# Final-norm output stage of the last MLP: deferred work queue drained one item per matmul chain, output tiles staged in the weight-load buffers, square sums moved to VectorE, output stores split over two DMA queues

A Trainium2 kernel in Tile, reviewed for correctness before it was run.

## The reference

~~~python
import math
import jax, jax.numpy as jnp
from jax import lax
import numpy as np
D_MODEL = 1024
BATCH = 1
SEQ = 1024
DEPTH = 2
GRID_W = 64
N_HEADS = 16
N_KV_HEADS = 4
HEAD_DIM = D_MODEL // N_HEADS
GROUP = N_HEADS // N_KV_HEADS
Q_BLOCK = 128
ROPE_THETA = 10000.0
ATTN_QKV = N_HEADS * HEAD_DIM + 2 * N_KV_HEADS * HEAD_DIM
GLA_HEADS = 4
GLA_DK = D_MODEL // 2 // GLA_HEADS
GLA_DV = D_MODEL // GLA_HEADS
GLA_QK = GLA_HEADS * GLA_DK
GLA_V = GLA_HEADS * GLA_DV
GATE_RANK = 16
GATE_TAU = 16.0
GLA_CHUNK = 64
GLA_IN = 2 * GLA_QK + 2 * GLA_V + 2 * GATE_RANK
D_FF = 4 * D_MODEL
N_MIXERS = 2
N_ATTN = (DEPTH + 1) // 2
N_GLA = DEPTH // 2
EPS = 1e-6
kernel_name = 'hybrid_gqa_axialrope_bigla_sqrelu'
def rmsnorm(x, g):
    x32 = x.astype(jnp.float32)
    y = x32 * lax.rsqrt(jnp.mean(x32 * x32, axis=-1, keepdims=True) + EPS)
    return (y * g.astype(jnp.float32)).astype(x.dtype)
def rope_angles(pos, dim):
    inv = ROPE_THETA ** (-jnp.arange(0, dim, 2, dtype=jnp.float32) / dim)
    ang = pos.astype(jnp.float32)[:, None] * inv[None, :]
    return jnp.cos(ang), jnp.sin(ang)
def apply_rot(x, cos, sin):
    half = x.shape[-1] // 2
    x32 = x.astype(jnp.float32)
    x1, x2 = x32[..., :half], x32[..., half:]
    c = cos[None, :, None, :]
    s = sin[None, :, None, :]
    return jnp.concatenate([x1 * c - x2 * s, x2 * c + x1 * s], axis=-1).astype(x.dtype)
def axial_rope(x, rope):
    cr, sr, cc, sc = rope
    half = HEAD_DIM // 2
    return jnp.concatenate([apply_rot(x[..., :half], cr, sr), apply_rot(x[..., half:], cc, sc)], axis=-1)
def attention_mixer(h, w_qkv, q_g, k_g, w_o, rope):
    B, S, _ = h.shape
    qkv = h @ w_qkv
    q, k, v = jnp.split(qkv, [N_HEADS * HEAD_DIM, (N_HEADS + N_KV_HEADS) * HEAD_DIM], axis=-1)
    q = rmsnorm(q.reshape(B, S, N_HEADS, HEAD_DIM), q_g)
    k = rmsnorm(k.reshape(B, S, N_KV_HEADS, HEAD_DIM), k_g)
    v = v.reshape(B, S, N_KV_HEADS, HEAD_DIM)
    q = axial_rope(q, rope)
    k = axial_rope(k, rope)
    n_blk = S // Q_BLOCK
    qb = jnp.moveaxis(q.reshape(B, n_blk, Q_BLOCK, N_KV_HEADS, GROUP, HEAD_DIM), 1, 0)
    scale = 1.0 / math.sqrt(HEAD_DIM)
    def block(qblk):
        s = jnp.einsum('bqhgd,bkhd->bhgqk', qblk, k, preferred_element_type=jnp.float32) * scale
        p = jax.nn.softmax(s, axis=-1).astype(v.dtype)
        return jnp.einsum('bhgqk,bkhd->bqhgd', p, v)
    o = lax.map(block, qb)
    o = jnp.moveaxis(o, 0, 1).reshape(B, S, N_HEADS * HEAD_DIM)
    return o @ w_o
def gla_chunked(q, k, v, logg):
    B, S, H, DK = q.shape
    DV = v.shape[-1]
    N = S // GLA_CHUNK
    to_c = lambda t: t.reshape(B, N, GLA_CHUNK, H, t.shape[-1]).transpose(0, 3, 1, 2, 4)
    q, k, v, logg = to_c(q), to_c(k), to_c(v), to_c(logg)
    b = jnp.cumsum(logg, axis=3)
    qe = q * jnp.exp(b)
    ke = k * jnp.exp(-b)
    mask = jnp.tril(jnp.ones((GLA_CHUNK, GLA_CHUNK), dtype=bool))
    a = jnp.einsum('bhncd,bhnjd->bhncj', qe, ke)
    a = jnp.where(mask, a, 0.0)
    o_intra = jnp.einsum('bhncj,bhnjv->bhncv', a, v)
    b_last = b[..., -1:, :]
    kd = k * jnp.exp(b_last - b)
    chunk_kv = jnp.einsum('bhncd,bhncv->bhndv', kd, v)
    decay = jnp.exp(b_last[..., 0, :])
    def step(state, inp):
        dec, ckv = inp
        return dec[..., None] * state + ckv, state
    init = jnp.zeros((B, H, DK, DV), jnp.float32)
    _, s_before = lax.scan(step, init, (jnp.moveaxis(decay, 2, 0), jnp.moveaxis(chunk_kv, 2, 0)))
    s_before = jnp.moveaxis(s_before, 0, 2)
    o = o_intra + jnp.einsum('bhncd,bhndv->bhncv', qe, s_before)
    return o.transpose(0, 2, 3, 1, 4).reshape(B, S, H, DV)
def gla_mixer(h, w_in, w_gate_up, b_gate, out_g, w_o):
    B, S, _ = h.shape
    f32 = jnp.float32
    proj = h @ w_in
    q, k, v, r, z = jnp.split(proj, [GLA_QK, 2 * GLA_QK, 2 * GLA_QK + GLA_V, 2 * GLA_QK + 2 * GLA_V], axis=-1)
    q = q.astype(f32).reshape(B, S, GLA_HEADS, GLA_DK) * (GLA_DK ** -0.5)
    k = k.astype(f32).reshape(B, S, GLA_HEADS, GLA_DK)
    v = v.astype(f32).reshape(B, S, GLA_HEADS, GLA_DV)
    z = z.astype(f32).reshape(B, S, 2, GATE_RANK)
    logit = jnp.einsum('bsir,ire->bsie', z, w_gate_up.astype(f32)) + b_gate.astype(f32)
    logg = (jax.nn.log_sigmoid(logit) / GATE_TAU).reshape(B, S, 2, GLA_HEADS, GLA_DK)
    o_f = gla_chunked(q, k, v, logg[:, :, 0])
    flip = lambda t: jnp.flip(t, axis=1)
    o_b = flip(gla_chunked(flip(q), flip(k), flip(v), flip(logg[:, :, 1])))
    o = rmsnorm(o_f + o_b, out_g).reshape(B, S, GLA_V)
    o = o * jax.nn.silu(r.astype(f32))
    return o.astype(h.dtype) @ w_o
def sq_relu_mlp(h, w_in, w_out):
    return jnp.square(jax.nn.relu(h @ w_in)) @ w_out
def setup_inputs(seed: int = 0) -> dict:
    key = jax.random.key(seed)
    ks = jax.random.split(key, 16)
    nrm = lambda k, shape, fan_in: jax.random.normal(k, shape, jnp.float32) * (fan_in ** -0.5)
    gain = lambda k, shape: 1.0 + 0.05 * jax.random.normal(k, shape, jnp.float32)
    return {
        'x': jax.random.normal(ks[0], (BATCH, SEQ, D_MODEL), jnp.float32),
        'norm_mix': gain(ks[1], (DEPTH, D_MODEL)),
        'norm_mlp': gain(ks[2], (DEPTH, D_MODEL)),
        'attn_w_qkv': nrm(ks[3], (N_ATTN, D_MODEL, ATTN_QKV), D_MODEL),
        'attn_q_norm': gain(ks[4], (N_ATTN, HEAD_DIM)),
        'attn_k_norm': gain(ks[5], (N_ATTN, HEAD_DIM)),
        'attn_w_o': nrm(ks[6], (N_ATTN, N_HEADS * HEAD_DIM, D_MODEL), N_HEADS * HEAD_DIM),
        'gla_w_in': nrm(ks[7], (N_GLA, D_MODEL, GLA_IN), D_MODEL),
        'gla_w_gate_up': nrm(ks[8], (N_GLA, 2, GATE_RANK, GLA_QK), GATE_RANK),
        'gla_b_gate': 0.1 * jax.random.normal(ks[9], (N_GLA, 2, GLA_QK), jnp.float32),
        'gla_out_norm': gain(ks[10], (N_GLA, GLA_DV)),
        'gla_w_o': nrm(ks[11], (N_GLA, GLA_V, D_MODEL), GLA_V),
        'mlp_w_in': nrm(ks[12], (DEPTH, D_MODEL, D_FF), D_MODEL),
        'mlp_w_out': nrm(ks[13], (DEPTH, D_FF, D_MODEL), D_FF),
        'final_norm': gain(ks[14], (D_MODEL,)),
    }
def reference(x, norm_mix, norm_mlp, attn_w_qkv, attn_q_norm, attn_k_norm, attn_w_o,
              gla_w_in, gla_w_gate_up, gla_b_gate, gla_out_norm, gla_w_o,
              mlp_w_in, mlp_w_out, final_norm):
    S = x.shape[1]
    rows = S // GRID_W
    row = jnp.repeat(jnp.arange(rows, dtype=jnp.int32), GRID_W)
    col = jnp.tile(jnp.arange(GRID_W, dtype=jnp.int32), rows)
    cr, sr = rope_angles(row, HEAD_DIM // 2)
    cc, sc = rope_angles(col, HEAD_DIM // 2)
    rope = (cr, sr, cc, sc)
    h = x
    for i in range(DEPTH):
        j = i // N_MIXERS
        hn = rmsnorm(h, norm_mix[i])
        if i % N_MIXERS == 0:
            h = h + attention_mixer(hn, attn_w_qkv[j], attn_q_norm[j], attn_k_norm[j], attn_w_o[j], rope)
        else:
            h = h + gla_mixer(hn, gla_w_in[j], gla_w_gate_up[j], gla_b_gate[j], gla_out_norm[j], gla_w_o[j])
        h = h + sq_relu_mlp(rmsnorm(h, norm_mlp[i]), mlp_w_in[i], mlp_w_out[i])
    return rmsnorm(h, final_norm)
_drawn_inputs = setup_inputs
def setup_inputs(seed=0):
    import zlib
    import numpy as np
    out = dict(_drawn_inputs(seed))
    spreads = {}
    factors = {'attn_q_norm': 8.0, 'attn_k_norm': 8.0, 'gla_b_gate': 3.001, 'gla_out_norm': 2.938}
    for name, (base, spread) in spreads.items():
        noise = np.random.default_rng([zlib.crc32(name.encode()), seed]).standard_normal(out[name].shape)
        drawn = base * np.exp(spread * noise) if base else spread * noise
        out[name] = __import__('jax').numpy.asarray(drawn.astype(out[name].dtype))
    for name, factor in factors.items():
        out[name] = (out[name] * factor).astype(out[name].dtype)
    return out
~~~

## The kernel before

This version passed the check below.

Parts that the change does not touch are left out, as marked.

~~~python
from contextlib import ExitStack
from functools import partial
from types import SimpleNamespace
import concourse.bass as bass
import concourse.tile as tile
from concourse import mybir
from concourse.masks import make_identity
F32 = mybir.dt.float32
F32R = mybir.dt.float32r
AF = mybir.ActivationFunctionType
ALU = mybir.AluOpType
AX = mybir.AxisListType
PSUM = bass.MemoryType.PSUM
DRAM = bass.MemoryType.DRAM
P = 128
D = 1024
S = 1024
KT = D // P
HN = S // 2
HALF = (slice(0, HN), slice(HN, S))
EPS = 1e-6
FF = 4096
NFT = FF // P
NPAIR = NFT // 2
NCH = S // P
LEAD = 22
LAG = 3
C_MIX0, C_MLP0, C_MIX1, C_MLP1, C_FIN, C_QA, C_QB, C_KA, C_KB, C_OUT, NCOL = 0, 8, 16, 24, 32, 40, 41, 42, 43, 44, 46
def trunk_kernel(tc, xT, wqk, wv, wo, win0, wout0, gqk, gv, gvz, gr, gate, gwo, win1, wout1, cols, rope, cmat, yT):
    nc = tc.nc
    def pool_of(stack, name, bufs=1, side=None):
        return stack.enter_context(tc.tile_pool(name=name, bufs=bufs, side=side, reuse_waits="tile"))
    with ExitStack() as top:
# ... lines 34 to 38 left out
        psum = top.enter_context(tc.tile_pool(name="psum", bufs=1, space=PSUM))
        dram = top.enter_context(tc.tile_pool(name="dram", bufs=1, space=DRAM))
        nc.scalar.preload_act_table_set("natural_log_exp_and_others")
        colt = const.tile([P, NCOL], F32, name="colt")
        nc.sync.dma_start(out=colt, in_=cols)
        gneg = const.tile([P, NCOL], F32, name="gneg")
        nc.vector.tensor_scalar_mul(gneg, colt, -0.5)
        ident = const.tile([P, P], F32, name="ident")
        make_identity(nc, ident)
        ones_f = const.tile([P, P], F32, name="ones_f")
        nc.vector.memset(ones_f, 1.0)
        ones = const.tile([P, P], F32R, name="ones")
        nc.scalar.copy(out=ones, in_=ones_f)
        epst = const.tile([P, 1], F32, name="epst")
        nc.vector.memset(epst, EPS)
        PS_BUFS = {"a": 4, "b": 2, "c": 2}
        class Turns:
            def __init__(self, *pools):
                self.order, self.n = [p for p, k in pools for _ in range(k)], 0
            def tile(self, *a, **k):
                self.n += 1
                return self.order[(self.n - 1) % len(self.order)].tile(*a, **k)
        def bank(tag):
            return psum.tile([P, HN], F32, tag=tag, name="ps_" + tag, bufs=PS_BUFS[tag])
# ... lines 63 to 65 left out
        def load_w(src, pool=None, tag="w", n=D):
            raw = env.raw.tile([P, D], F32, tag="raw", name="raw")
            nc.sync.dma_start(out=raw[:, :n], in_=src)
            pl = pool or wpool
            wh = pl.tile([P, D], F32R, tag=tag + "h", name=tag + "h")
            wl = pl.tile([P, D], F32R, tag=tag + "l", name=tag + "l")
# ... lines 72 to 85 left out
        def newton(x, n, out=None):
            w = x.shape[-1]
            r0 = env.tmp.tile([P, HN], F32, tag="rs_r", name="rs_r")[:, :w]
            nc.scalar.activation(out=r0, in_=x, func=AF.Ln, bias=epst, scale=1.0 / n)
            nc.scalar.activation(out=r0, in_=r0, func=AF.Exp, scale=-0.5)
            t = env.tmp.tile([P, HN], F32, tag="rs_t", name="rs_t")[:, :w]
# ... lines 92 to 96 left out
        class SumSquares:
            def __init__(self, eng):
                self.eng, self.acc = eng, None
            def add(self, part, sq=None):
                sq = sq or env.tmp.tile([P, HN], F32, tag="sq", name="sq", bufs=2)[:, : part.shape[-1]]
# ... lines 102 to 105 left out
            def parts(self, ah=None, al=None):
                ah = ah or env.tmp.tile([P, HN], F32R, tag="sqh", name="sqh")
                al = al or env.tmp.tile([P, HN], F32R, tag="sql", name="sql")
                split(ah, al, self.acc)
                self.acc = ah, al
            def total(self, mat, tag="c", whole=False):
                if whole:
                    ps = bank(tag)
# ... lines 114 to 123 left out
        def gain_split(h, g, xh, xl, k, half, sums=None):
            xh[k][half] = big.tile([P, HN], F32R, tag="hi", name="xh")
            xl[k][half] = big.tile([P, HN], F32R, tag="lo", name="xl")
# ... lines 127 to 136 left out
        kv_dram = dram.tile([4, P, S], F32, name="kv_dram")
        q_dram = [dram.tile([4, P, S], F32, name=f"q_dram{t}") for t in range(4)]
        with ExitStack() as at:
# ... lines 140 to 144 left out
            rx = pool.tile([P, 2, HN], F32, name="rx")
            rx2 = pool.tile([P, 2, HN], F32, name="rx2")
            rt = const.tile([P, NCH], F32, name="rt")
# ... lines 148 to 150 left out
            for half in range(2):
                for k in range(KT):
                    xr[k][half] = xpool.tile([P, HN], F32, tag="xr", name="xr")
# ... lines 154 to 162 left out
            def x_squares(half):
                for k in range(KT):
                    xsums[half].add(xr[k][half], xr[k][half])
                xsums[half].parts(*[pool.tile([P, HN], F32R, tag=f"qo{2 * half + i}", name="xsq") for i in range(2)])
            tabs = pool.tile([P, 2, S], F32, name="tabs")
# ... lines 168 to 183 left out
            va = apool.tile([P, NCH, 2, 3, 64], F32R, name="va")
            vb = apool.tile([P, NCH, 2, 3, 64], F32R, name="vb")
# ... lines 186 to 189 left out
            def load_k(g):
                a = kp.tile([P, S], F32R, tag="k1", name="k1")
                b = kp.tile([65, S], F32R, tag="k2", name="k2")
# ... lines 193 to 199 left out
            def load_q(h):
                qp = qps[min(h % 3, 1)]
                a = qp.tile([P, S], F32R, tag="q1", name="q1")
                b = qp.tile([65, S], F32R, tag="q2", name="q2")
# ... lines 204 to 209 left out
                mx[h] = sp.tile([P, 16], F32, tag="mx", name="mx")
# ... lines 211 to 215 left out
            def max_end(h):
# ... lines 217 to 220 left out
                row = sp.tile([8, P], F32R, tag="row", name="row")
                nc.scalar.copy(out=row, in_=pt[:8, :P])
                nc.sync.dma_start(out=q2[h][64:65].rearrange("p (a b) -> p a b", a=8).bitcast(F32), in_=row.bitcast(F32))
            blk = pool.tile([P, P], F32R, name="blk")
            blk_f = pool.tile([P, HN], F32, tag="t2", name="blk_f")[:, :P]
            nc.sync.dma_start(out=blk_f, in_=rope[:, 2 * S :])
            nc.scalar.copy(out=blk, in_=blk_f)
            def qk_tile(t, w=None):
                w = w or [load_w(wqk[2 * t]), load_w(wqk[2 * t + 1])]
                ga, gb = (C_KA, C_KB) if t == 4 else (C_QA, C_QB)
                for half in range(2):
# ... lines 232 to 239 left out
                    for ps, g, nm in ((pab[0], ga, "qa"), (pab[1], gb, "qb")):
                        u = pool.tile([P, HN], F32, tag=nm, name=nm, bufs=2)
# ... lines 242 to 249 left out
            def products(half, a, b):
                cc, ss = tabs[:, 0, HALF[half]], tabs[:, 1, HALF[half]]
                out = []
                for i, (u, v, op) in enumerate(((a, b, ALU.subtract), (b, a, ALU.add))):
                    t1 = pool.tile([P, HN], F32, tag=f"t1{i}", name="t1", bufs=2)
                    t2 = pool.tile([P, HN], F32, tag="t2", name="t2")
# ... lines 256 to 260 left out
            def rotate(t, half, sums, ab, out):
                sl = HALF[half]
                out = out or products(half, *ab)
                xq = pool.tile([P, HN], F32, tag="xq", name="xq")
                nc.vector.tensor_tensor(out=xq, in0=sums.total(blk), in1=rx2[:, half], op=ALU.mult)
                r = newton(xq, 1)
                for i, t1 in enumerate(out):
                    nc.vector.scalar_tensor_tensor(out=t1, in0=t1, scalar=(0.25 if t == 4 else 0.03125), in1=r, op0=ALU.mult, op1=ALU.mult)
                    hi = pool.tile([P, HN], F32R, tag=f"qo{i}", name="qoh")
                    lo = pool.tile([P, HN], F32R, tag=f"qo{2 + i}", name="qol")
# ... lines 271 to 274 left out
            def v_tiles():
                for c in range(NCH):
# ... lines 277 to 290 left out
                    vft = env.tmp.tile([P, HN], F32, tag="sq", name="vf", bufs=2)
# ... lines 292 to 311 left out
            def scores(h, half, c):
# ... lines 313 to 316 left out
                p = pp.tile([P, HN], F32, tag="p", name="p", bufs=3)
                phh = pp.tile([P, HN], F32R, tag="ph", name="ph")
                pll = pp.tile([P, HN], F32R, tag="pl", name="pl")
# ... lines 320 to 327 left out
            def values():
# ... lines 329 to 332 left out
                po = out_bank[0]
                two = slice(g % 2, g % 2 + 2)
                mm3(po, va[:, c, g // 2, two].rearrange("p a d -> p (a d)"), vb[:, c, g // 2, two].rearrange("p a d -> p (a d)"),
                    phh, pll, c == 0, c == NCH - 1)
                if c < NCH - 1:
                    return
                if h % 2 == 0:
                    oh[h // 2][half] = big.tile([P, HN], F32R, tag="hi", name="oh")
                    ol[h // 2][half] = big.tile([P, HN], F32R, tag="lo", name="ol")
                dst_h, dst_l = oh[h // 2][half], ol[h // 2][half]
                r0 = env.tmp.tile([P, HN], F32, tag="rs_r", name="r0")
                tt = env.tmp.tile([P, HN], F32, tag="rs_t", name="tt")
                top_, bot = slice(0, 64), slice(64, P)
                orow, srow = (bot, top_) if g % 2 else (top_, bot)
                nc.scalar.activation(out=r0[srow], in_=po[srow], func=AF.Ln)
                nc.scalar.activation(out=r0[srow], in_=r0[srow], func=AF.Exp, scale=-1.0)
                nc.vector.tensor_tensor(out=tt[srow], in0=po[srow], in1=r0[srow], op=ALU.mult)
                nc.vector.scalar_tensor_tensor(out=tt[orow], in0=tt[srow], scalar=-2.0, in1=r0[srow], op0=ALU.add, op1=ALU.mult)
                nc.vector.scalar_tensor_tensor(out=r0[orow], in0=po[orow], scalar=-1.0, in1=tt[orow], op0=ALU.mult, op1=ALU.mult)
                rows = bot if h % 2 else top_
                nc.scalar.copy(out=dst_h[rows], in_=r0[orow])
# ... lines 354 to 360 left out
            for step in range(256):
                h = step // 16
                scores(h, step // 8 % 2, step % 8)
                while unit < min(256, step + LEAD):
                    n, i = unit // 16, unit % 16
                    if i == 0:
# ... lines 367 to 377 left out
            begun = [proj("b", ahead[m], (oh, ol), 0) for m in range(2)]
            while queue:
                values()
            right.close()
        h_dram = dram.tile([KT, P, S], F32, name="h_dram")
        def mm_into(ps, parts, start):
            for i, (wh, wl, xh, xl) in enumerate(parts):
                nc.tensor.matmul(ps, wh, xh, start=start and i == 0, stop=False, skip_group_check=not start)
                nc.tensor.matmul(ps, wh, xl, start=False, stop=False, skip_group_check=not start)
                nc.tensor.matmul(ps, wl, xh, start=False, stop=i == len(parts) - 1, skip_group_check=not start)
        class Weights:
            def __init__(self, block, pool, order=("11", "12", "21", "22")):
                self.block, self.pool = block, pool
                self.raw = {}
                self.load(*order)
            def load(self, *order):
                for rc in order:
                    self.raw[rc] = t = self.pool.tile([P, D], F32, tag="raw", name="raw")
                    nc.sync.dma_start(out=t.rearrange("p (i n) -> p i n", i=2), in_=self.block(int(rc[0]) - 1, int(rc[1]) - 1))
            def combine(self, reload=True):
                if "S1" not in self.raw:
                    raw = self.raw
                    a11, a12, a21, a22 = (raw.pop(k) for k in ("11", "12", "21", "22"))
                    nc.vector.tensor_tensor(out=a22, in0=a21, in1=a22, op=ALU.add)
                    nc.vector.tensor_tensor(out=a21, in0=a11, in1=a21, op=ALU.subtract)
                    nc.vector.tensor_tensor(out=a11, in0=a22, in1=a11, op=ALU.subtract)
                    nc.vector.tensor_tensor(out=a12, in0=a12, in1=a11, op=ALU.subtract)
                    raw.update(S1=a22, S2=a11, S3=a21, S4=a12)
                    if reload:
                        self.load("22")
            def factor(self, p):
                raw = self.raw
                if p not in ("P1", "P2"):
                    self.combine()
                src = raw[{"P1": "11", "P2": "12", "P3": "S4", "P4": "22", "P5": "S1", "P6": "S2", "P7": "S3"}[p]]
                wh = wpool.tile([P, D], F32R, tag="wh", name="wh")
                wl = wpool.tile([P, D], F32R, tag="wl", name="wl")
                split(wh, wl, src)
                return wh, wl
        def relu_sq(t, src):
            nc.scalar.activation(out=t, in_=src, func=AF.Relu)
            return nc.scalar.activation(out=t, in_=t, func=AF.Square)
        B11, B21, B22, T1, T2, T3, T4 = range(7)
        RIGHT = {"P1": B11, "P2": B21, "P3": B22, "P4": T4, "P5": T1, "P6": T2, "P7": T3}
        def mlp_in(win, x, hx, hid, hid_dram):
# ... lines 423 to 425 left out
            def begin(g):
                if g < ngr:
                    weights[g] = Weights(lambda r, c: blocks[g, r, c], env.raw, ("11", "12") if g == 1 else ("22", "11", "21", "12"))
            def prep(g, p):
                factors[g, p] = weights[g].factor(p)
# ... lines 431 to 436 left out
            def store(g, i, what, t):
                nc.sync.dma_start(out=hid_dram[what, 2 * g + i], in_=t)
            def tile_of(g, nm):
                pl = hx if g < 2 and nm == "s1" else hid
                return pl.tile([P, HN], F32, tag="hx", name=nm)
            def run(g, p):
# ... lines 443 to 448 left out
                for i in range(2):
                    ps = (alpha if p in ("P1", "P6", "P7", "P4") else beta)[g][i]
                    parts = []
                    for k in range(4):
                        ks = slice(i * HN + k * P, i * HN + k * P + P)
                        parts.append((wh[:, ks], wl[:, ks], xs[0][k], xs[1][k]))
                    mm_into(ps, parts, p in ("P1", "P2", "P5"))
                    t = tiles.setdefault((g, i), {})
# ... lines 457 to 460 left out
                    elif p in ("P2", "P7", "P3"):
                        c = t[{"P2": "s1", "P7": "s5", "P3": "s2"}[p]]
                        nc.vector.tensor_tensor(out=c, in0=ps, in1=c, op=ALU.add)
                        end = relu_sq(c, c)
                        if p == "P2":
# ... lines 466 to 491 left out
        def mlp_out(wout, hid_dram, ht, raw2, hst, done):
            blocks = wout.rearrange("(j i a) p (b n) -> j a b p i n", i=2, a=2, b=2)
            ngr = NPAIR // 4
            weights, factors, alpha, beta, loads = {}, {}, {}, {}, {}
            ends = done.ends
            def begin(g):
                if g < ngr:
                    for sub in range(2):
                        weights[g, sub] = Weights(partial(lambda j, r, c: blocks[j, c, r], 2 * g + sub), raw2 if sub else env.raw)
            def load(g, p, sub):
                loads[g, p, sub] = t = hst.tile([P, 2, HN], F32, tag="hst", name="hst")
                j = 4 * g + 2 * sub
                nc.sync.dma_start(out=t, in_=hid_dram[RIGHT[p], j : j + 2].rearrange("i p n -> p i n"))
            def prep(g, p, sub):
                t = loads.pop((g, p, sub))
                w = weights[g, sub].factor(p)
                xs = []
                for i in range(2):
                    hi = big.tile([P, HN], F32R, tag="hi", name="hh")
                    lo = big.tile([P, HN], F32R, tag="lo", name="hl")
                    split(hi, lo, t[:, i])
                    xs.append((hi, lo))
                factors[g, p, sub] = w, xs
            def parts(f, m, sl=slice(0, HN)):
                (wh, wl), xs = f
                out = []
                for i in range(2):
                    ms = slice(i * HN + m * P, i * HN + m * P + P)
                    out.append((wh[:, ms], wl[:, ms], xs[i][0][:, sl], xs[i][1][:, sl]))
                return out
            DST = {"P1": (0, 0), "P2": (0, 0), "P6": (0, 1), "P7": (4, 1), "P4": (4, 0), "P5": (4, 1), "P3": (0, 1)}
            LAST = {"P2": 0, "P4": 0, "P5": 1, "P3": 1}
            def run(g, p, sub):
# ... lines 525 to 530 left out
                row, half = DST[p]
                def drain(m, sl=slice(0, HN)):
                    h = ht[row + m][half][:, sl]
                    nc.vector.tensor_tensor(out=h, in0=chain[m][:, sl], in1=h, op=ALU.add)
                def close():
                    while ends:
                        ends.pop(0)()
                f = factors[g, p, sub]
                if g == ngr - 1 and p == "P3" and done.quarters:
                    if sub == 0:
                        return
                    for q in range(2):
                        sl = slice(q * 256, q * 256 + 256)
                        for m in range(4):
                            mm_into(chain[m][:, sl], parts(factors[g, p, 0], m, sl) + parts(f, m, sl), False)
                            if m == 1:
                                close()
                            drain(m, sl)
                            done(m, half, sl)
                    close()
                    return
                for m in range(4):
                    mm_into(chain[m], parts(f, m), start and sub == 0)
                    close()
                    if sub:
                        drain(m)
                        if g == ngr - 1 and p in LAST:
                            done(row + m, half)
            steps = [(g, p, sub) for g in range(ngr) for p in ("P1", "P2", "P6", "P7", "P4", "P5", "P3") for sub in range(2)]
            return steps, begin, load, prep, run
        class Finish:
            quarters = True
            def __init__(self, ht, pool):
                self.ht, self.pool, self.late = ht, pool, None
                self.sums = SumSquares(nc.gpsimd)
                self.seg = {}
                self.ends = []
            def norm(self, half, sl, ps, eng):
                n = sl.stop - sl.start
                ro = newton(ps, D, wpool.tile([P, HN], F32, tag="ro", name="ro", bufs=2)[:, :n])
                per = HN // n
                for k0 in range(0, KT, per):
                    y = self.pool.tile([P, HN], F32, tag="y", name="y", bufs=2)
                    for i in range(per):
                        k = k0 + i
                        h = self.ht[k][half][:, sl]
                        if eng is nc.vector:
                            eng.scalar_tensor_tensor(out=y[:, i * n : i * n + n], in0=h, scalar=gneg[:, C_FIN + k : C_FIN + k + 1], in1=ro, op0=ALU.mult, op1=ALU.mult)
                            continue
                        nc.scalar.activation(out=h, in_=h, func=AF.Copy, scale=gneg[:, C_FIN + k : C_FIN + k + 1])
                        eng.tensor_tensor(out=y[:, i * n : i * n + n], in0=h, in1=ro, op=ALU.mult)
                    o = slice(half * HN + sl.start, half * HN + sl.stop)
                    nc.sync.dma_start(out=yT[k0 : k0 + per, :, o].rearrange("a p n -> p a n"), in_=y.rearrange("p (a n) -> p a n", a=per))
            def square(self, m, half, sl):
                sq = self.pool.tile([P, HN // 2], F32, tag="s2", name="sq", bufs=5)
                nc.scalar.activation(out=sq, in_=self.ht[m][half][:, sl], func=AF.Square)
                return sq
            def __call__(self, m, half, sl=None):
                if half == 0:
                    self.sums.add(self.ht[m][0])
                    if m == KT - 1:
                        self.sums.parts()
                        self.ends.append(lambda: self.norm(0, slice(0, HN), self.sums.total(ones, "a"), nc.gpsimd))
                    return
                if m >= 4:
                    for q in range(2):
                        s = slice(q * 256, q * 256 + 256)
                        sq = self.square(m, 1, s)
                        if m > 4:
                            nc.gpsimd.tensor_tensor(out=sq, in0=self.seg[q], in1=sq, op=ALU.add)
                        self.seg[q] = sq
                    return
                q = sl.start // 256
                sq = self.square(m, 1, sl)
                if m < 3:
                    nc.vector.tensor_tensor(out=sq, in0=self.seg[q], in1=sq, op=ALU.add)
                    self.seg[q] = sq
                    return
                def end():
                    ps = bank("a")[:, :256]
                    nc.tensor.matmul(ps, ones_f, self.seg[q], start=True, stop=False)
                    nc.tensor.matmul(ps, ones_f, sq, start=False, stop=True)
                    self.norm(1, sl, ps, nc.vector)
                self.ends.append(end)
        class Next:
            quarters = False
            def __init__(self, ht):
                self.ht = ht
                self.x = halves(KT), halves(KT)
                self.sums = [SumSquares(nc.gpsimd) for _ in range(2)]
                self.ro = [None, None]
                self.ends = []
            def __call__(self, m, half, sl=None):
                h = self.ht[m][half]
                gain_split(h, C_MIX1, *self.x, m, half, self.sums[half])
                nc.sync.dma_start(out=h_dram[m][:, HALF[half]], in_=h)
            def norm_of(self, half):
                self.ro[half] = self.sums[half].rms(D, wpool.tile([P, HN], F32, tag="ro", name="ro", bufs=2))
        def layer_rest(w, src, o, gcol, win, wout, last, ahead, begun):
            hid_dram = dram.tile([7, NPAIR, P, HN], F32, name=f"hid_dram{last}")
            hm_dram = dram.tile([KT, P, S], F32, name=f"hm_dram{last}")
            with ExitStack() as ph:
                env.raw = Turns((wraw, 2), (pool_of(ph, "mraw", 4), 4))
                with ExitStack() as one:
                    hx = pool_of(one, "hx", 4, side="right")
                    hid = pool_of(one, "hid", 16, side="right")
                    scratch = one.enter_context(ExitStack())
                    env.tmp = pool_of(scratch, "tmpr", side="right")
                    big2 = pool_of(one, "big2", 8)
                    ht = halves(KT)
                    for m0, half in ((0, 0), (0, 1), (4, 1), (4, 0)):
                        for m in range(m0, m0 + 4):
                            ht[m][half] = hid.tile([P, HN], F32, tag="hx", name="h")
                    x = [([None] * 4, [None] * 4) for _ in range(7)]
                    r = [None, None]
                    def xsplit(what, k, t, pool):
                        x[what][0][k] = pool.tile([P, HN], F32R, tag="hi", name="xh")
                        x[what][1][k] = pool.tile([P, HN], F32R, tag="lo", name="xl")
                        split(x[what][0][k], x[what][1][k], t)
                    def mid_norm(half, sums):
                        r[half] = sums.rms(D, whole=half == 1, out=wpool.tile([P, HN], F32, tag="ro", name="rm", bufs=2))
                    def normed(k, half):
                        t = ht[k][half]
                        nc.vector.scalar_tensor_tensor(out=t, in0=t, scalar=gneg[:, gcol + k : gcol + k + 1], in1=r[half], op0=ALU.mult, op1=ALU.mult)
                        return t
                    todo = []
                    steps, begin, prep, run, combine, reload = mlp_in(win, x, hx, hid, hid_dram)
                    weights_ahead = iter(steps)
                    for half in range(2):
                        sums = SumSquares(nc.vector if half else nc.gpsimd)
                        for m in range(KT):
                            if half and m == 2:
                                mid_norm(0, first)
                                todo = list(range(KT))
                            if ahead:
                                wm = ahead.pop(0)
                            else:
                                wm = load_w(w[m])
                            xr = hx.tile([P, HN], F32, tag="hx", name="xr")
                            nc.sync.dma_start(out=xr, in_=src[m][:, HALF[half]])
                            ps = begun.pop(0) if begun else proj("b" if m % 4 == 0 else "a", wm, o, half)
                            h = ht[m][half]
                            nc.vector.tensor_tensor(out=h, in0=ps, in1=xr, op=ALU.add)
                            sums.add(h)
                            nc.sync.dma_start(out=hm_dram[m][:, HALF[half]], in_=h)
                            for _ in range(2):
                                if todo:
# ... lines 678 to 682 left out
                            if half and m == 6:
                                prep(*next(weights_ahead))
                                prep(*next(weights_ahead))
                                combine()
                        first = sums
                    mid_norm(1, first)
                    ramp = iter(steps)
# ... lines 690 to 693 left out
                    for k in range(4):
                        normed(k, 1)
                        nc.vector.tensor_tensor(out=ht[k][0], in0=ht[k][1], in1=ht[k][0], op=ALU.subtract)
                        xsplit(T1, k, ht[k][0], big)
                    for _ in range(2):
                        run(*next(ramp))
# ... lines 700 to 702 left out
                    for k in range(4):
                        t2 = env.tmp.tile([P, HN], F32, tag="sq" if k < 2 else "t2", name="t2", bufs=2)
                        t2s.append(t2)
                        nc.vector.tensor_tensor(out=t2, in0=normed(4 + k, 1), in1=ht[k][0], op=ALU.subtract)
                        xsplit(T2, k, t2, big)
                    prep(*next(weights_ahead))
                    def t3():
                        for k in range(4):
                            nc.vector.tensor_tensor(out=ht[k][1], in0=ht[4 + k][1], in1=ht[k][1], op=ALU.subtract)
                            xsplit(T3, k, ht[k][1], big)
                    def b22():
                        for k in range(4):
                            xsplit(B22, k, ht[4 + k][1], big)
                    def t4():
                        for k in range(4):
                            nc.vector.tensor_tensor(out=ht[4 + k][0], in0=ht[4 + k][0], in1=t2s[k], op=ALU.subtract)
                        scratch.close()
                        big3 = pool_of(one, "big3", 4)
                        for k in range(4):
                            xsplit(T4, k, ht[4 + k][0], big3)
                    behind = {(0, "P5"): t3, (0, "P6"): b22, (0, "P7"): t4}
                    for g, p in ramp:
# ... lines 725 to 730 left out
                        if (g, p) in behind:
                            with tc.issue_after(end.ins):
                                behind[g, p]()
                env.tmp = pool_of(ph, "tmp2", side="right")
                raw2 = pool_of(ph, "raw2", 4)
                hst = pool_of(ph, "hst", 3)
                raw2 = Turns((raw2, 4), (pool_of(ph, "raw3", 2), 2))
                hp = pool_of(ph, "hacc", side="right")
                ht = halves(KT)
                for half in range(2):
                    for m in range(KT):
                        ht[m][half] = hp.tile([P, HN], F32, name=f"h{m}_{half}")
                done = Finish(ht, pool_of(ph, "fin", side="right")) if last else Next(ht)
                steps, begin, load, prep, run = mlp_out(wout, hid_dram, ht, raw2, hst, done)
                begin(0)
                for st in steps[:2]:
                    load(*st)
                prep(*steps[0])
                rows = {0: (0, 0), 1: (0, 1), 3: (4, 1), 5: (4, 0)}
                for n, st in enumerate(steps):
                    if n in rows:
                        row, half = rows[n]
                        for m in range(row, row + 4):
                            nc.sync.dma_start(out=ht[m][half], in_=hm_dram[m][:, HALF[half]])
                    if n + 2 < len(steps):
                        load(*steps[n + 2])
# ... lines 757 to 761 left out
                if last:
                    return
                return done.x, done.ro, [partial(done.norm_of, half) for half in range(2)]
        x, rg, norms = layer_rest(wo, xT, (oh, ol), C_MLP0, win0, wout0, False, ahead, begun)
        og_dram = dram.tile([2, KT, P, S], F32, name="og_dram")
        with ExitStack() as ph:
            xh, xl = x
            env.raw, env.tmp = wraw, pool_of(ph, "tmp")
            g1 = pool_of(ph, "g1")
            gc = pool_of(ph, "gc")
            g2 = pool_of(ph, "g2", 2)
            cm = gc.tile([P, 2 * P], F32, name="cm")
            nc.sync.dma_start(out=cm, in_=cmat)
            mask = cm[:, :P].bitcast(mybir.dt.uint32)
            diag = cm[:, P:]
            zt = gc.tile([98, S], F32R, name="zt")
            rt = gc.tile([P, NCH], F32, name="rt")
            nc.scalar.activation(out=zt[96:98].rearrange("p (a b) -> p a b", b=P), in_=ones_f[96:98, None].to_broadcast([2, NCH, P]), func=AF.Copy)
            def log_sigmoid(ps, out=None):
                e = g2.tile([P, HN], F32, tag="ls_e", name="ls_e")
                nc.scalar.activation(out=e, in_=ps, func=AF.Abs)
                nc.scalar.activation(out=e, in_=e, func=AF.Exp, scale=-1.0)
                nc.scalar.activation(out=e, in_=e, func=AF.Ln, bias=1.0)
                o = e if out is None else out
                four = (lambda t: t.rearrange("p (a b) -> p a b", b=P)) if len(o.shape) > 2 else (lambda t: t)
                nc.vector.scalar_tensor_tensor(out=o, in0=four(ps), scalar=0.0, in1=four(e), op0=ALU.min, op1=ALU.subtract)
                return o
            def in_proj(hd, late=None):
                first = hd == 0
                graw = g2.tile([98, 256], F32, tag="graw", name="graw", bufs=1)
                gt = g2.tile([98, 256], F32R, tag="gt", name="gt", bufs=1)
                nc.sync.dma_start(out=graw, in_=gate[:, hd])
                nc.scalar.activation(out=gt[96:98], in_=graw[96:98], func=AF.Copy, scale=0.0)
                nc.scalar.copy(out=gt[:97], in_=graw[:97])
                nc.vector.tensor_tensor(out=gt[64:98], in0=graw[64:98], in1=gt[64:98].bitcast(F32), op=ALU.subtract)
                kt = g2.tile([P, S], F32, tag="kt", name="kt")
                qt = g2.tile([P, S], F32, tag="qt", name="qt", bufs=1)
                def feat(t, w, half, scale):
                    ps = proj("a" if first else "b", w, x, half)
                    if norms and t is qt:
                        norms.pop(0)()
                    nc.vector.scalar_tensor_tensor(
                        out=t[:, HALF[half]], in0=ps, scalar=-0.5 * scale, in1=rg[half], op0=ALU.mult, op1=ALU.mult)
                wq = load_w(gqk[2 * hd]) if first else None
                wk = load_w(gqk[2 * hd + 1])
# ... lines 807 to 810 left out
                lg = g1.tile([P, 2, NCH, P + 1], F32, tag="lg", name="lg")
                nc.gpsimd.memset(lg[:, :, :, 0], 0.0)
                ex = g1.tile([P, 2, NCH, 3], F32, tag="ex", name="ex")
                mid = g1.tile([P, 2, 2, NCH], F32, tag="mid", name="mid")
                def logits(d, half):
                    ps = bank("c")
                    nc.tensor.matmul(ps, gt[:, d * P : d * P + P], zt[:, HALF[half]], start=True, stop=True)
                    c4 = slice(half * 4, half * 4 + 4)
                    log_sigmoid(ps, lg[:, d, c4, 1:])
                    for c in range(half * 4, half * 4 + 4):
                        nc.vector.tensor_tensor_scan(out=lg[:, d, c, 1:], data0=ones_f, data1=lg[:, d, c, 1:], initial=0.0, op0=ALU.mult, op1=ALU.add)
                    if d == 0:
                        return
# ... lines 824 to 842 left out
                v = g2.tile([P, NCH, 256], F32, tag="v", name="v")
                behind = []
                for c in range(NCH - 1, -1, -1):
# ... lines 846 to 860 left out
                    z = g2.tile([P, 32], F32, tag="z", name="z")
# ... lines 862 to 874 left out
            def silu_r(hd):
                sr = []
                for e in range(2):
                    w = load_w(gr[2 * hd + e])
                    t = g1.tile([P, S], F32, tag=f"sr{e}", name=f"sr{e}")
# ... lines 880 to 888 left out
            def sweep_back(qt, kt, lg, v):
                qe = g1.tile([P, NCH, 2, P], F32, tag="qe", name="qe")
                am = g1.tile([P, NCH, P], F32, tag="am", name="am")
                sb_ = g1.tile([P, NCH, 256], F32, tag="sb", name="sb")
                kf = g1.tile([P, NCH, P], F32, tag="kf", name="kf")
                lg, ex, mid = lg
                kes, kns, state = {}, {}, [None]
                def decays(c):
                    cs = slice(c * P, c * P + P)
                    e1 = g2.tile([P, 2, P], F32, tag="e1", name="e1")
                    e2 = g2.tile([P, 2, P], F32, tag="e2", name="e2")
# ... lines 900 to 903 left out
                    ke = kes[c] = g2.tile([P, 2, P], F32, tag="ke", name="ke")
                    nc.vector.tensor_tensor(out=ke, in0=e2, in1=kt[:, None, cs].to_broadcast([P, 2, P]), op=ALU.mult)
                    nc.vector.tensor_tensor(out=qe[:, c], in0=e1, in1=qt[:, None, cs].to_broadcast([P, 2, P]), op=ALU.mult)
                def weights(c):
# ... lines 908 to 913 left out
                    if c > 0:
                        kns[c] = g2.tile([P, P], F32, tag="kn", name="kn")
# ... lines 916 to 921 left out
                def states(c):
# ... lines 923 to 925 left out
                    if c > 0:
                        pk = bank("a")
                        nc.tensor.matmul(pk[:, :256], kns.pop(c), v[:, c], start=True, stop=True)
                        n = g2.tile([P, 256], F32, tag="st", name="st")
# ... lines 930 to 938 left out
            def gate_out(hd, half, sr, po):
# ... lines 940 to 944 left out
                for e in range(2):
                    y = env.tmp.tile([P, HN], F32, tag="sq", name="y", bufs=2)
                    nc.vector.scalar_tensor_tensor(out=y, in0=po[e], scalar=gneg[:, C_OUT + e : C_OUT + e + 1], in1=r, op0=ALU.mult, op1=ALU.mult)
                    nc.vector.tensor_tensor(out=y, in0=y, in1=sr[e][:, sl], op=ALU.mult)
                    if hd == 3:
                        k = 2 * hd + e
                        gh[k][half] = big.tile([P, HN], F32R, tag="hi", name="og")
                        gl[k][half] = big.tile([P, HN], F32R, tag="lo", name="og")
                        split(gh[k][half], gl[k][half], y)
                        continue
                    yh = env.tmp.tile([P, HN], F32R, tag="sqh", name="yh")
                    yl = env.tmp.tile([P, HN], F32R, tag="sql", name="yl")
# ... lines 957 to 959 left out
            def sweep_out(hd, v, sr, qe, am, sb_, kf, ex):
                late, state, sfs = None, [None], {}
                def states(c):
# ... lines 963 to 966 left out
                    if st is not None:
                        sf = sfs[c] = g2.tile([P, 256], F32, tag="sf", name="sf")
                        nc.vector.tensor_scalar(out=sf, in0=st, scalar1=ex[:, 0, c, 0:1], scalar2=None, op0=ALU.mult)
                    if c < NCH - 1:
                        n = g2.tile([P, 256], F32, tag="stf", name="stf")
# ... lines 972 to 997 left out
            for hd in range(4):
# ... lines 999 to 1001 left out
                if hd == 3:
                    ahead = [load_w(gwo[m]) for m in range(3)]
                    for half in range(2):
                        for k in range(6):
                            for i, dst, tag in ((0, gh, "hi"), (1, gl, "lo")):
                                dst[k][half] = big.tile([P, HN], F32R, tag=tag, name="og")
# ... lines 1008 to 1015 left out
def _layout(inp):
# ... lines 1017 to 1060 left out
    for c, v in ((C_QA, g("attn_q_norm")[0]), (C_KA, g("attn_k_norm")[0])):
        cols[:, c] = np.tile(v[dim], 4)
        cols[:, c + 1] = np.tile(v[dim + 16], 4)
# ... lines 1064 to 1067 left out
    ang = np.tile(ang.reshape(32, S), (4, 1)).astype(np.float64)
# ... lines 1069 to 1074 left out
_OUT = (KT, P, S)
def kernel(**inputs):
# ... lines 1077 to 1083 left out
    for name, a in _layout(inputs).items():
        arrays[f"in_{name}_dram"] = a
        args.append(nc.dram_tensor(f"in_{name}_dram", a.shape, _mybir.dt.from_np(a.dtype), kind="ExternalInput").ap())
    args.append(nc.dram_tensor("out_dram", _OUT, F32, kind="ExternalOutput").ap())
# ... lines 1088 to 1092 left out
~~~

## The change

The final norm and its stores are cut into small pieces, and one piece is released after each matmul chain, so that they fill gaps between chains instead of arriving in one block. Empty entries at the front of the queue let the square sums finish before the ones-matmul is issued. Output tiles move into the raw weight slots, which are nearly idle by then and allow larger stores. The square sums and the final scaling leave GpSimd for VectorE, and the last stores alternate between the SP and ACT queues.

~~~diff
--- before.py
+++ after.py
@@ -532,9 +532,9 @@
                 def drain(m, sl=slice(0, HN)):
                     h = ht[row + m][half][:, sl]
                     nc.vector.tensor_tensor(out=h, in0=chain[m][:, sl], in1=h, op=ALU.add)
                 def close():
-                    while ends:
+                    if ends:
                         ends.pop(0)()
                 f = factors[g, p, sub]
                 if g == ngr - 1 and p == "P3" and done.quarters:
                     if sub == 0:
@@ -542,46 +542,41 @@
                     for q in range(2):
                         sl = slice(q * 256, q * 256 + 256)
                         for m in range(4):
                             mm_into(chain[m][:, sl], parts(factors[g, p, 0], m, sl) + parts(f, m, sl), False)
-                            if m == 1:
-                                close()
                             drain(m, sl)
                             done(m, half, sl)
-                    close()
+                            close()
+                    while ends:
+                        close()
                     return
                 for m in range(4):
                     mm_into(chain[m], parts(f, m), start and sub == 0)
-                    close()
                     if sub:
                         drain(m)
                         if g == ngr - 1 and p in LAST:
                             done(row + m, half)
+                    close()
             steps = [(g, p, sub) for g in range(ngr) for p in ("P1", "P2", "P6", "P7", "P4", "P5", "P3") for sub in range(2)]
             return steps, begin, load, prep, run
         class Finish:
             quarters = True
             def __init__(self, ht, pool):
-                self.ht, self.pool, self.late = ht, pool, None
-                self.sums = SumSquares(nc.gpsimd)
+                self.ht, self.pool = ht, pool
+                self.sums = SumSquares(nc.vector)
                 self.seg = {}
                 self.ends = []
-            def norm(self, half, sl, ps, eng):
+            def outputs(self, half, sl, ro, k0, per, q=None):
                 n = sl.stop - sl.start
-                ro = newton(ps, D, wpool.tile([P, HN], F32, tag="ro", name="ro", bufs=2)[:, :n])
-                per = HN // n
-                for k0 in range(0, KT, per):
-                    y = self.pool.tile([P, HN], F32, tag="y", name="y", bufs=2)
-                    for i in range(per):
-                        k = k0 + i
-                        h = self.ht[k][half][:, sl]
-                        if eng is nc.vector:
-                            eng.scalar_tensor_tensor(out=y[:, i * n : i * n + n], in0=h, scalar=gneg[:, C_FIN + k : C_FIN + k + 1], in1=ro, op0=ALU.mult, op1=ALU.mult)
-                            continue
-                        nc.scalar.activation(out=h, in_=h, func=AF.Copy, scale=gneg[:, C_FIN + k : C_FIN + k + 1])
-                        eng.tensor_tensor(out=y[:, i * n : i * n + n], in0=h, in1=ro, op=ALU.mult)
-                    o = slice(half * HN + sl.start, half * HN + sl.stop)
-                    nc.sync.dma_start(out=yT[k0 : k0 + per, :, o].rearrange("a p n -> p a n"), in_=y.rearrange("p (a n) -> p a n", a=per))
+                y = env.raw.tile([P, D], F32, tag="raw", name="y")
+                for i in range(per):
+                    k = k0 + i
+                    nc.vector.scalar_tensor_tensor(
+                        out=y[:, i * n : i * n + n], in0=self.ht[k][half][:, sl], scalar=gneg[:, C_FIN + k : C_FIN + k + 1], in1=ro, op0=ALU.mult, op1=ALU.mult)
+                o = slice(half * HN + sl.start, half * HN + sl.stop)
+                (q or nc.sync).dma_start(out=yT[k0 : k0 + per, :, o].rearrange("a p n -> p a n"), in_=y[:, : per * n].rearrange("p (a n) -> p a n", a=per))
+            def scale(self, ps, n):
+                return newton(ps, D, wpool.tile([P, HN], F32, tag="ro", name="ro", bufs=2)[:, :n])
             def square(self, m, half, sl):
                 sq = self.pool.tile([P, HN // 2], F32, tag="s2", name="sq", bufs=5)
                 nc.scalar.activation(out=sq, in_=self.ht[m][half][:, sl], func=AF.Square)
                 return sq
@@ -589,36 +584,45 @@
                 if half == 0:
                     self.sums.add(self.ht[m][0])
                     if m == KT - 1:
                         self.sums.parts()
-                        self.ends.append(lambda: self.norm(0, slice(0, HN), self.sums.total(ones, "a"), nc.gpsimd))
+                        ro = []
+                        self.ends += [lambda: None] * 3
+                        self.ends.append(lambda: ro.append(self.scale(self.sums.total(ones, "a"), HN)))
+                        for k in range(0, KT, 2):
+                            self.ends.append(lambda k=k: self.outputs(0, slice(0, HN), ro[0], k, 2))
                     return
                 if m >= 4:
                     for q in range(2):
                         s = slice(q * 256, q * 256 + 256)
                         sq = self.square(m, 1, s)
                         if m > 4:
-                            nc.gpsimd.tensor_tensor(out=sq, in0=self.seg[q], in1=sq, op=ALU.add)
+                            nc.vector.tensor_tensor(out=sq, in0=self.seg[q], in1=sq, op=ALU.add)
                         self.seg[q] = sq
                     return
                 q = sl.start // 256
                 sq = self.square(m, 1, sl)
                 if m < 3:
                     nc.vector.tensor_tensor(out=sq, in0=self.seg[q], in1=sq, op=ALU.add)
                     self.seg[q] = sq
                     return
+                ro = []
                 def end():
                     ps = bank("a")[:, :256]
                     nc.tensor.matmul(ps, ones_f, self.seg[q], start=True, stop=False)
                     nc.tensor.matmul(ps, ones_f, sq, start=False, stop=True)
-                    self.norm(1, sl, ps, nc.vector)
+                    ro.append(self.scale(ps, 256))
+                if q == 0:
+                    self.ends += [lambda: None] * 3
                 self.ends.append(end)
+                for i, k in enumerate(range(0, KT, 2) if q else (0, 4)):
+                    self.ends.append(lambda i=i, k=k: self.outputs(1, sl, ro[0], k, 2 if q else 4, nc.scalar if i % 2 else nc.sync))
         class Next:
             quarters = False
             def __init__(self, ht):
                 self.ht = ht
                 self.x = halves(KT), halves(KT)
-                self.sums = [SumSquares(nc.gpsimd) for _ in range(2)]
+                self.sums = [SumSquares(nc.vector) for _ in range(2)]
                 self.ro = [None, None]
                 self.ends = []
             def __call__(self, m, half, sl=None):
                 h = self.ht[m][half]
~~~

## The check

The check is the build for the chip, then a run in the instruction-level simulator with its race detector on. The run must end, and the outputs must be finite and agree with the reference within bounds. The ways it can end:

A. it passes
B. a data race: two accesses to the same memory (SBUF, PSUM or DRAM) that nothing orders, a PSUM bank conflict among them
C. a semaphore race: a wait that different increments can meet, or an increment or clear that is not ordered with a wait and can change what the wait sees
D. deadlock or hang: instructions wait on each other for ever, whether the build finds the cycle, the simulator stops, or the run times out
E. NaN or inf turns up in an output or on the way
F. wrong values: finite, but they differ from the reference by more than the check allows
G. a read of memory that was never written or still holds another tile's data, or an access out of bounds
H. the build refuses the kernel: no space, an operand or instruction that the hardware rules do not allow, or a check of the builder such as low-precision accumulation
I. the chip stops the program with an error

## The review, before the run

**Queue of deferred work.** `ends = done.ends` is bound once. `self.ends += [lambda: None] * 3` extends a list in place, so both names keep the same object.

In the last group, P4 sub 1 at m=3 appends eight entries: three empty, the scale, and outputs k=0,2,4,6. The `close()` after it takes one empty entry. P5 sub 0 takes two empty entries, the scale and output 0. P5 sub 1 takes outputs 2, 4 and 6, so the queue is empty before P3, whose sub 0 returns early.

In P3, q=0 m=3 appends six entries and pops one. q=1 pops two empty entries and then `end` of quarter 0 at m=2. At m=3 five entries are appended and one output is popped. `while ends: close()` drains the rest. Every `ro[0]` is read after its append. For `Next` the list stays empty.

**Closures.** `k=k` and `i=i` are bound as defaults. `ro`, `sl`, `q` and `sq` are locals of one `__call__`. `self.seg[0]` is read late, but quarter 1 only writes `self.seg[1]`.

**Data readiness.** Half 0 outputs read `ht[k][0]`, whose last writers are P2 and P4; P5 and P3 write half 1. Quarter 0 reads columns 0:256 of half 1 after all four of its drains. Quarter 1 is queued only at its own m=3. Tile orders these reads after the drains.

**Output slots, the least trusted place.** `y = env.raw.tile([P, D], F32, tag="raw", name="y")` shares wraw and mraw with the sub 0 weights. The last group takes five tiles: four loads and the reloaded "22". Ten output tiles follow, and no weight load comes after them.

At the first output, the P3 factor source S4 should be the only raw weight tile still needed. Each pool in the rotation appears to hold at least two slots, so one pinned tile cannot block it. S4's release needs only its split, which depends on no output tile. Each output tile is released by its own DMA, issued directly after its writes. No cycle appears.

**Other slots.**
- "s2" has five slots. At q=1 m=2 the live tiles are two held for `end`, the running sum and the new square: four.
- "ro" has two slots. The half 0 scale is finished before quarter 0 takes one, and quarter 1 can take the half 0 slot.
- "sqh" and "sql" live from `parts()` to the total two chains later, and no visible code takes these tags in between.

**PSUM.** `total(ones, "a")` and `bank("a")` use the same tag in the same phases as before, at most two chains later. P5 and P3 likely avoid needing all four "a" banks. `start=True` falls on a separate bank, so no open chain loses its has_written bits.

**Uninitialised reads and bounds.** Sizes are 2×512, 4×256 and 2×256. The last writes only the first 512 columns, and the store reads exactly `y[:, : per * n]`. The stores are disjoint and cover all eight row tiles of yT for columns 0:512, 512:768 and 768:1024.

**DMA queues.** `nc.scalar if i % 2 else nc.sync` issues plain fp32 copies, which the Trainium skill's page on DMA allows from either SP or ACT. Tile supplies the waits for both. An ACT store waits on VectorE, whose `ro` comes from ACT work earlier in the order, so there is no loop. This is the first visible use of the ACT queue and leaves a small residual risk.

**Engines and numerics.** `SumSquares(nc.vector)` already runs in `layer_rest`. Adding squares on VectorE instead of GpSimd remains fp32. The half 0 product h·gneg·ro is the formula already used for the quarters, and the -0.5 in `gneg` still pairs with Newton's factor of -2. All operands start at partition 0.

**Build.** Dropping "y" from the "fin" pool lowers SBUF use. No visible caller of `norm` or `late` remains.

Chances: A 0.92, B 0.015, C 0.01, D 0.025, E 0.003, F 0.01, G 0.007, H 0.008, I 0.002.
Forecast: A.

## The result

The version passed the check. It also gave the right result on a Trainium2 chip.

## Which parts matter

Each of these was run through the same check:

- the change without its part at lines 536 to 536 (from `while ends:`) of the kernel before: passed the check
- the change without its part at lines 546 to 554 (from `if m == 1:`) of the kernel before: produced NaN or inf ("output 0 (1, 1024, 1024): relative error nan (under 2e-2 is asked for); farthest at (0, 512, 0): nan for 0.29371482133865356; 524288 of 1048576 elements are not finite")

## Why

**The queue must be empty at the end.** In `Finish`, output stores are issued from entries in `ends`, as before, and `close()` now takes one entry per call. In the last group, P4 sub 1 at m=3 appends eight entries. One goes at once, four after the chains of P5 sub 0, three after P5 sub 1.

In P3, q=0 m=3 appends six entries and takes one. q=1 takes three more in m=0 to 2, appends five at m=3 and takes one. Six remain: the last output of quarter 0, the `end` of quarter 1 and its four outputs. `while ends:` with `close()` before the `return` issues them.

The second run took out this drain together with the `close()` after each P3 chain, and shows that the two together are needed. By the count above, leaving out the drain alone would still lose the six entries (not run). With lines 546 to 554 put back, P3 has three pops: at m=1 of each quarter, and one after the loop. At q=0 m=1 the queue is empty. The other two take empty entries, so neither `end` nor any half 1 output is issued.

The result matches in size: 524288 of 1048576 elements are not finite, which is 512 positions times 1024 features, and the place named starts at position 512. Half 0 was stored. Whether that run kept the `close()` added after the `done` call is not clear, but the count for P3 is the same either way.

**The pacing is not needed for correctness.** With `while ends:` kept in `close()`, every batch drains as soon as it is appended, and the run passed. Taking one entry at a time, and the three empty entries, therefore, as far as this check shows, only move work in time. That run also asks for output slots earlier than the full change does.

**One list, bound values.** `self.ends += [lambda: None] * 3` extends the list that `ends = done.ends` names. Writing `self.ends = self.ends + ...` would leave `run` with the old list and lose entries (not run). `lambda k=k:` and `lambda i=i, k=k:` fix the rows; without the defaults each entry in a batch would use the last `k` (not run). `ro` is filled by an entry that stands ahead of every reader of `ro[0]`.

**Data under the outputs.** Half 0 of `ht` gets its last writes in P2 and P4, before the half 0 entries are appended. Quarter q is queued at its own m=3, after four drains of those columns. Tile orders each read behind the drain that wrote it.

**Raw slots.** Ten output tiles follow the last five weight tiles in `env.raw`. Each is freed by its own store, whose data come from the VectorE writes before it. An output placed ahead of a weight split that it had to wait for could have blocked; the passing build shows that none did.

**Partial width.** The 2×256 outputs fill half of `y`, and the store reads `y[:, : per * n]`. Storing all of `y` would not fit the target and would read bytes that this tile never wrote (not run).

**Not settled.** No run isolates the move of sums from GpSimd to VectorE, the ACT queue for stores, or the empty entries. The size of `wraw` and the prep order are in lines left out.

## On a chip

This version gave the right result on a Trainium2 chip, so what stays open is other timings, not that run. The change puts more dependent adds on VectorE, and the Trainium skill's page "VectorE: DVE Perf Modes" says that a read of what the same engine has just written can be stale on silicon without a semaphore; here that rests on the waits Tile emits.

## The review in hindsight

The forecast was right. The deciding step was the count of appends against pops through P4, P5 and P3, ending with "`while ends: close()` drains the rest". The second run bears on that line: without the part that holds it and the `close()` after each P3 chain, all of half 1 is missing.

The review put the least trust in the raw slots, which held even when one run drained the queue at once. It named the tail drain without saying what would be lost if it were absent.

There is one miscount. It says "sqh" and "sql" live "from `parts()` to the total two chains later". By its own count the scale is taken after m=2 of P5 sub 0, so three chains come in between. The conclusion does not depend on it.

## What to carry to other kernels

When deferred work changes from being drained whole to one item per step, count appends and pops over the last trips and look for a full drain before the return. Here the run without the P3 pops and the final drain left exactly half of the output not finite, so compare the number and place of bad elements with the stores that were queued last. Pacing alone was free to change here, as far as one run of the check shows: draining each batch at once also passed. In another kernel it moves the slot requests, so check those again.
